# Transformer block: gated SSM, convolution and attention branches, then mixture of experts

A Trainium2 kernel in raw Bass, and a series of changes to it. Each change is traced through the code, then its result is given.

The kernel is written as one instruction stream per engine, with every cross-engine order made by a named semaphore in S. It computes modulation, an SSM branch, a convolution branch and windowed attention, merges them, and routes each token to four of 32 experts. The router turns expert counts into block numbers in qs_t, and pe, act and ve each run a loop over expert pairs with an inner loop over blocks q of 64 tokens. In a block ve builds the selection matrices SEL and SELG, pe transposes SELG into PSUM bank 5 and runs the gate, up and down products, act copies and applies sigmoids, and sp streams gate and up weights into two alternating buffers and down weights into one. Semaphores such as sel, selgt, xg, gup, sg and act count these steps per block, so each wait on them in the block loops is written as a multiple of q plus a constant.

## The inputs

The reference program's inputs, by name, type and shape:

~~~text
x: float32 [1, 256, 1024]
c: float32 [1, 1024]
ctx: float32 [1, 256, 1024]
c_ctx: float32 [1024]
w_mod: float32 [1, 1024, 6144]
b_mod: float32 [1, 6144]
norm1_g: float32 [1, 1024]
norm2_g: float32 [1, 1024]
w_in: float32 [1, 1024, 4864]
ssm_lam_re: float32 [1, 2, 16, 64]
ssm_lam_im: float32 [1, 2, 16, 64]
ssm_log_dt: float32 [1, 2, 16]
ssm_b_re: float32 [1, 2, 16, 64, 16]
ssm_b_im: float32 [1, 2, 16, 64, 16]
ssm_c_re: float32 [1, 2, 16, 16, 64]
ssm_c_im: float32 [1, 2, 16, 16, 64]
ssm_d: float32 [1, 256]
w_glu: float32 [1, 256, 256]
w_ssm_out: float32 [1, 256, 1024]
conv_w: float32 [1, 3, 256]
w_conv_out: float32 [1, 256, 1024]
q_norm_g: float32 [1, 64]
k_norm_g: float32 [1, 64]
attn_sinks: float32 [1, 8]
w_attn_out: float32 [1, 512, 1024]
w_o: float32 [1, 1024, 1024]
w_router: float32 [1, 1024, 32]
b_router: float32 [1, 32]
w_gate_up: float32 [1, 32, 1024, 2048]
b_gate_up: float32 [1, 32, 2048]
w_down: float32 [1, 32, 1024, 1024]
b_down: float32 [1, 32, 1024]
~~~

## The kernel

This version passes the check below. Parts that the changes do not touch are left out, as marked.

~~~python
from contextlib import ExitStack
import math
import numpy as np
import concourse.bass as bass
from concourse import mybir
ALU = mybir.AluOpType
ACT = mybir.ActivationFunctionType
AX = mybir.AxisListType
F32 = mybir.dt.float32
I32 = mybir.dt.int32
U32 = mybir.dt.uint32
P = 128
D = 1024
KC = D // P
T = 256
TT = T // P
GRID_W = 64
HD, NQ, NKV = 64, 8, 2
NP = NQ // NKV
SG, SH, SS = 16, 16, 64
L = 8
NCH = 2 * T // L
CCH = NCH // 2
NE, F = 32, 1024
FC = F // P
NB = 64
EPS = 1e-6
LIMIT, ALPHA = 7.0, 1.702
NEG = -1e30
BANK = 512
TWO_PI = 2 * math.pi
PI_A = 6.28125
PI_B = float(np.float32(np.floor((TWO_PI - PI_A) * 2**20) / 2**20))
PI_C = float(np.float32(TWO_PI - PI_A - PI_B))
ROUND = 1.5 * 2**23
GELU_C, GELU_S = 0.044715, 2 * math.sqrt(2 / math.pi)
V_BMOD, V_N1, V_N2, V_C, V_CCTX, V_D, V_TAPS, V_ROWS = 0, 48, 56, 64, 72, 80, 82, 88
def build(nc, x, c, ctx, c_ctx, w_mod, b_mod, norm1_g, norm2_g, w_in, ssm_lam_re, ssm_lam_im,
# ... lines 39 to 41 left out
    with ExitStack() as stack:
        def sbuf(name, width, dtype=F32):
            return stack.enter_context(nc.sbuf_tensor(name, [P, width], dtype))
# ... lines 45 to 54 left out
        silu_t = sbuf("silu", 3 * P)
        selgt_t = sbuf("selgt", 2 * T)
        act_a = sbuf("act_a", 512)
        act_t = sbuf("act_t", 512)
# ... lines 59 to 64 left out
        qs_t = stack.enter_context(nc.sbuf_tensor("qs", [1, NE + 1], I32))
        def view(t, at, pattern, /, **sizes):
            n = 1
            for v in sizes.values():
                n *= v
            names = list(sizes)
            return t[:, at:at + n].rearrange(f"p ({' '.join(names)}) -> p {pattern or ' '.join(names)}", **sizes)
        GU = [view(even_w, 0, "", k=KC, n=2 * F), view(odd_w, 0, "", k=KC, n=2 * F)]
        DN = view(down_w, 0, "", k=FC, n=D)
        X = view(toks, 0, "", t=TT, d=D)
        H2 = view(hid, 0, "", t=TT, d=D)
        CX = H2
        ZS = view(hid, 0, "", r=2, g=SG, c=NCH)
        ZR = view(even_w, 15360, "", r=2, g=SG, c=CCH)
        SCT = [even_w[:, 1024:1536], even_w[:, 1536:2048]]
        HT = view(wide, 0, "", k=KC, t=2 * T)
        H2T = view(wide, 0, "", k=KC, t=T)
        BROW = wide[:, 2048:4096]
        GS, XG, GL, UP = wide[:, 0:512], view(wide, 512, "", c=4, n=P), wide[:, 1024:1536], wide[:, 1536:2048]
        IDN, BEF, IOTA, ONES = idn_t[:, :], bef_t[:, :], iota_t[:, :], ones_t[:, :]
        SILU = view(silu_t, 0, "", k=KC, m=32)
        SELG = view(silu_t, 0, "", t=TT, m=3 * NB)
        COS, SIN = view(act_a, 320, "", t=TT, d=32), view(act_a, 384, "", t=TT, d=32)
        SEL = view(rt_t, 0, "", t=TT, n=NB)
        SELGT = view(selgt_t, 0, "", h=2, t=T)
        ACTA, ACTT = act_a, view(act_t, 0, "", c=4, n=P)
        UT = view(ut_t, 0, "", m=2, t=2 * T)
        G2ROW = ut_t
        VEC = vec_t
        MOD = view(mod_t, 0, "", w=6, k=KC, v=2)
        A1 = view(ab_t, 0, "", k=KC, v=2)
        A2 = ab_t[:, 16:24]
        LG, MK, GM, TE = (view(rt_t, 64 * i, "", t=TT, e=NE) for i in range(4))
        PM = view(rt_t, 256, "", t=TT, e=NE)
# ... lines 99 to 102 left out
        STAT = rt_t[:, 320:384]
        GT = act_a
        PAR, PAI = (view(down_w, 7808 + 160 * i, "", k=5, r=2, g=SG) for i in range(2))
        PA = view(selgt_t, 256, "", r=2, k=8, g=SG)
        QST = rt_t[:, 64:136]
        AC = view(rt_t, 160, "", b=2, n=12)
        SINKS = act_a[:, 448:456]
# ... lines 110 to 112 left out
        MZ = view(down_w, 2048, "", g=SG, j=P)
        UC = view(even_w, 0, "", g=SG, j=L, h=SH)
        YC = view(even_w, 0, "", j=L, d=T)
        U2 = view(even_w, 2048, "", g=SG, c=NCH)
        YS, YA = view(even_w, 3072, "", m=2, t=T), view(even_w, 3584, "", m=2, t=T)
        W1T = view(even_w, 4096, "", r=2, g=SG, s=P)
        TMP = [view(even_w, 4096 + 2048 * i, "", g=SG, j=L, h=SH) for i in range(2)]
        CM = view(even_w, 8192, "", r=2, g=SG, j=P)
        CMV = view(even_w, 8192, "", r=2, g=SG, j=L, h=SH)
        TZ = view(even_w, 12288, "", g=SG, j=P)
        QP = view(even_w, 14336, "", t=TT, i=NP + 1, d=P)
        BB = view(even_w, 14336, "", r=2, g=SG, z=2, h=SH)
        BBV = BB
        BP = view(even_w, 14336 + 1024, "", r=2, g=SG, h=SH)
        YCONV = view(act_t, 0, "", m=2, t=T)
        CT = view(even_w, 15872, "", r=2, g=SG, h=SH)
        BRAW = view(down_w, 5632, "", r=2, g=SG, h=SH)
        CRAW = view(down_w, 6144, "", r=2, a=2, s=P)
        LRAW = rt_t[0:SG, 0:256].rearrange("p (r s) -> p r s", r=2)
        LAM = view(act_a, 0, "", n=20, g=SG)
        POW = view(selgt_t, 0, "", r=2, k=L, g=SG)
        EXPO = view(selgt_t, 256, "", r=2, j=L, g=SG)
        SSMO = view(even_w, 4096, "", k=2, n=D)
        CONVO = view(even_w, 6144, "", k=2, n=D)
        ATTO = view(even_w, 8192, "", k=NP, n=D)
        MERG = view(even_w, 12288, "", k=KC, t=T)
        VROWS = down_w[:, 8064:8192]
        MODR = [act_t[:, :], down_w[:, 5632:6144], down_w[:, 6144:6656]]
        DG = view(odd_w, 8192, "", n=4, c=P)
        XN = view(down_w, 0, "", t=4, d=D)
        QK = view(down_w, 0, "", t=TT, h=NQ + NKV, d=HD)
        YAT = view(down_w, 0, "", i=NP, t=T)
        KCX = view(down_w, 1280, "", t=TT, h=NKV, d=HD)
        VV = view(down_w, 1536, "", c=4, d=P)
        QT = view(down_w, 2048, "", i=NP, t=T)
        KT = view(down_w, 3072, "", g=2, t=2 * T)
        PR = view(down_w, 4096, "", b=2, h=2, k=BANK)
        BCX = view(down_w, 4096, "", i=6, t=T)
        PT = view(even_w, 0, "", c=4, q=2 * P)
        GSG = view(down_w, 2048, "", b=2, s=3, t=T)
        QKG = view(down_w, 7680, "", q=2, d=HD)
        MASK = view(down_w, 6656, "", t=TT, k=BANK)
        WR = view(down_w, 7680, "", k=KC, e=NE)
        BR = down_w[:, 7936:7968]
        BDN = down_w[0:NE, 2048:3072]
        G1ROW, A2ROW, S2ROW = down_w[:, 3072:4096], down_w[:, 4096:5120], down_w[:, 5120:6144]
        WGLU = view(odd_w, 6144, "", k=2, n=T)
        names = """small x_ld ctx_ld const ssm_ld c_ld lam_ld braw_ld bmod_ld qk_ld
# ... lines 161 to 168 left out
            rt_pe ex_in ex_out mk_ok pos_pe tab qs_pe qs_ok acc0
            sel gathered selgt gs xt xg gup glu sg actm act atp at dnp yc scat shift
            dve act_s pool fin out_s ssmo_ld dgk xn_t_free""".split()
        S = {n: stack.enter_context(nc.semaphore("s_" + n)) for n in names}
        PS = stack.enter_context(nc.psum_tensor("ps", [P, 8, BANK], F32))
# ... lines 174 to 176 left out
        RA = view(odd_w, 0, "", k=KC, n=1024)
        RB = view(odd_w, 8192, "", k=KC, n=1024)
        RAM, RBM = view(odd_w, 0, "", k=4, n=2048), view(odd_w, 8192, "", k=4, n=2048)
        RAG, RBG = view(odd_w, 0, "", k=KC, s=3, n=T), view(odd_w, 8192, "", k=KC, s=3, n=T)
        @block.sync
        def _(sp):
            def load(dst, src, name):
                sp.dma_start(dst, src).then_inc(S[name], 16)
            for k in range(4):
                load(RAM[:, k, :], w_mod_v[:, k, 0:2048], "ra_ld")
            for k in range(4):
                load(RBM[:, k, :], w_mod_v[:, 4 + k, 0:2048], "rb_ld")
            sp.wait_ge(S["ra_free"], 1)
            load(RA, w_in_v[:, :, 0:1024], "ra_ld")
            sp.wait_ge(S["rb_free"], 1)
            load(view(odd_w, 8192, "", k=KC, n=768), w_in_v[:, :, 1024:1792], "rb_ld")
            for third in (1, 2):
                sp.wait_ge(*((S["bcx_pe"], 6) if third == 1 else (S["ra_free"], 2)))
                for k in range(4):
                    load(RAM[:, k, :], w_mod_v[:, k, third * 2048:(third + 1) * 2048], "ra_ld")
                sp.wait_ge(*((S["qk_pe"], TT) if third == 1 else (S["rb_free"], 2)))
                for k in range(4):
                    load(RBM[:, k, :], w_mod_v[:, 4 + k, third * 2048:(third + 1) * 2048], "rb_ld")
            for m in range(4):
                R, r = (RAG, "ra") if m % 2 == 0 else (RBG, "rb")
                sp.wait_ge(*((S[r + "_free"], 3) if m < 2 else (S["g_pe"], 4 * m - 5)))
                for s in range(3):
                    load(R[:, :, s, :], w_in_v[:, :, 1792 + s * D + m * T:1792 + s * D + (m + 1) * T], r + "_ld")
                if m == 0:
                    load(WGLU, w_glu[0].rearrange("(k p) n -> p k n", p=P), "wglu_ld")
                if m == 1:
                    sp.wait_ge(S["y_pe"], 1)
                    load(SSMO, w_ssm_out[0].rearrange("(k p) n -> p k n", p=P), "br_ld")
                    load(CONVO, w_conv_out[0].rearrange("(k p) n -> p k n", p=P), "br_ld")
                    for g in range(NKV):
                        load(ATTO[g * HD:(g + 1) * HD], w_attn_out[0, g * NP * HD:(g + 1) * NP * HD].rearrange("(i d) n -> d i n", d=HD), "br_ld")
            sp.wait_ge(S["g_pe"], 11)
            load(RA, w_o[0].rearrange("(k p) n -> p k n", p=P), "ra_ld")
            sp.wait_ge(S["merge_done"], 1)
            load(WR, w_router[0].rearrange("(k p) e -> p k e", p=P), "router_ld")
            load(BR[0:1, :], b_router, "router_ld")
            load(BDN, b_down[0], "bd_ld")
            def load_gu(par, e):
                for k in range(0, KC, 2):
                    load(GU[par][:, k:k + 2, :], w_gate_up[0, e, k * P:(k + 2) * P, :].rearrange("a (k p) n -> p (a k) n", p=P), f"gu_ld{par}")
                load(BROW[32 * par:32 * par + 1, :], b_gate_up[0, e, :], f"gu_ld{par}")
            def load_dn(e):
                for k in range(0, FC, 4):
                    load(DN[:, k:k + 4, :], w_down[0, e, k * P:(k + 4) * P, :].rearrange("a (k p) n -> p (a k) n", p=P), "dn_ld")
            sp.wait_ge(S["wo_pe"], 1)
            sp.wait_ge(S["yssm_ok"], 1)
            load_gu(0, slice(0, 1))
            sp.wait_ge(S["acc0"], 1)
            sp.wait_ge(S["h2_ok"], TT)
            sp.wait_ge(S["mk_ok"], 1)
            load_dn(slice(0, 1))
            load_gu(1, slice(1, 2))
            sp.wait_ge(S["qs_ok"], 1)
            done = sp.value_load(qs_t[0:1, 1:2], min_val=0, max_val=4 * NE)
            sp.wait_ge(S["dnp"], done)
            load_dn(slice(1, 2))
            with sp.Fori(1, NE // 2) as pair:
                for par in range(2):
                    e = pair * 2 + par
                    two_ago = sp.value_load(qs_t[0:1, bass.ds(e - 1, 1)], min_val=0, max_val=4 * NE)
                    last_one = sp.value_load(qs_t[0:1, bass.ds(e, 1)], min_val=0, max_val=4 * NE)
                    sp.wait_ge(S["gup"], two_ago * 2)
                    load_gu(par, bass.ds(e, 1))
                    sp.wait_ge(S["dnp"], last_one)
                    load_dn(bass.ds(e, 1))
            sp.wait_ge(S["fin"], 1)
            sp.dma_start(out[0].rearrange("(t p) d -> p t d", p=P), X).then_inc(S["out_s"], 16)
            sp.wait_ge(S["out_s"], 16)
        @block.tensor
        def _(pe):
            mm, tp = pe.matmul, pe.transpose
            def need(name, n=1):
                pe.wait_ge(S[name], n)
            need("const", 48)
            need("vec_ld", 16 * 7)
            tp(PS[:, 7, 0:V_ROWS], VROWS[0:V_ROWS, :], IDN[0:V_ROWS, 0:V_ROWS]).then_inc(S["vec_t"], 1)
            need("lam_ld", 64)
            for r in range(2):
                last = tp(PS[:, 6, r * SG:(r + 1) * SG], LRAW[:, r, :], IDN[0:SG, 0:SG])
            last.then_inc(S["lam_t"], 1)
            need("c_ld", 128)
            for r in range(2):
                for a in range(2):
                    last = tp(PS[:, 5, (r * 2 + a) * P:(r * 2 + a + 1) * P], CRAW[:, r, a, :], IDN)
            last.then_inc(S["ct_t"], 1)
            def modulation(third, bank):
                for k in range(KC):
                    R, r = (RAM, "ra") if k < 4 else (RBM, "rb")
                    if k % 4 == 0:
                        need(r + "_ld", (64, 144, 208)[third])
                    for q in range(4):
                        last = mm(PS[32 * q:32 * q + 32, bank, :], SILU[:, k, :], R[:, k % 4, q * BANK:(q + 1) * BANK],
                                  start=(k == 0), stop=(k == KC - 1), tile_position=(0, 32 * q))
                    if k == 3:
                        last.then_inc(S["ra_free"], 1)
                last.then_inc(S["rb_free"], 1)
            def modulation_columns(third, bank):
                need("modr_ok", third + 1)
                for cc in range(4):
                    last = tp(PS[:, bank, cc * P:(cc + 1) * P], MODR[third][:, cc * P:(cc + 1) * P], IDN)
                last.then_inc(S["modt_pe"], 1)
            need("silu2")
            modulation(0, 4)
            need("xn_ok", 4)
            for k in range(KC):
                if k >= 4:
                    need("ht_ok_a" if k % 2 == 0 else "ht_ok_v", (k - 4) // 2 + 1)
                for t in range(4):
                    last = tp(PS[:, k % 4, t * P:(t + 1) * P], XN[:, t, k * P:(k + 1) * P], IDN)
                last.then_inc(S["xnt_pe"], 1)
                if k == 3:
                    need("lam_ok"); need("ct_ok")
                    modulation_columns(0, 5)
            need("ht_ok_a", 4)
            need("ht_ok_v", 4)
            need("ra_ld", 80)
            for m in range(2):
# ... lines 299 to 307 left out
            RQ = view(odd_w, 8192, "", k=KC, n=768)
# ... lines 309 to 478 left out
            with pe.Fori(0, NE // 2) as pair:
                for par in range(2):
                    e = pair * 2 + par
                    first = pe.value_load(qs_t[0:1, bass.ds(e, 1)], min_val=0, max_val=4 * NE)
                    end = pe.value_load(qs_t[0:1, bass.ds(e + 1, 1)], min_val=1, max_val=4 * NE)
                    with pe.Fori(first, end) as q:
                        pe.wait_ge(S["sel"], q + 1)
# ... lines 486 to 489 left out
                        for h in range(2):
                            for t in range(TT):
                                last = tp(PS[:, 5, h * T + t * P:h * T + (t + 1) * P], SELG[:, t, (1 - h) * NB:(1 - h) * NB + P], IDN)
                        last.then_inc(S["selgt"], 1)
                        pe.wait_ge(S["gs"], q + 1)
                        for i in range(4):
# ... lines 496 to 499 left out
                        def gate_up(j, ks):
                            for k in ks:
                                for h in range(2):
                                    mm(PS[h * NB:(h + 1) * NB, 4 + j, :], XG[:, k % 4, (k // 4) * NB:(k // 4 + 1) * NB],
                                       GU[par][:, k, h * F + j * BANK:h * F + (j + 1) * BANK], start=(k == 0), stop=False)
                        def gate_up_bias(j):
                            for h in range(2):
                                last = mm(PS[h * NB:(h + 1) * NB, 4 + j, :], ONES[32 * par:32 * par + 1, 0:NB],
                                          BROW[32 * par:32 * par + 1, h * F + j * BANK:h * F + (j + 1) * BANK], start=False, stop=True)
                            last.then_inc(S["gup"], 1)
                        def act_turned(j, bank):
                            pe.wait_ge(S["act"], 2 * q + j + 1)
                            for i in range(2):
                                last = tp(PS[:, bank, i * P:(i + 1) * P], ACTA[:, j * T + i * P:j * T + (i + 1) * P], IDN)
                            last.then_inc(S["atp"], 1)
                        def down(j):
                            pe.wait_ge(S["at"], 2 * q + j + 1)
                            for i in range(2):
                                for hh in range(2):
                                    for h in range(2):
                                        last = mm(PS[h * NB:(h + 1) * NB, 6, :], ACTT[:, 2 * j + i, hh * NB:(hh + 1) * NB],
                                                  DN[:, hh * 4 + 2 * j + i, h * BANK:(h + 1) * BANK],
                                                  start=(j + i + hh == 0), stop=(j + i + hh == 3))
                            return last
# ... lines 524 to 539 left out
        def _(act):
            n = [0]
            def do(ins):
                n[0] += 1
                return ins.then_inc(S["act_s"], 1)
            def settle():
                act.wait_ge(S["act_s"], n[0])
            def tell(name, k=1):
                settle()
                act.sem_inc(S[name], k)
            def need(name, k=1):
                act.wait_ge(S[name], k)
            def load(dst, src, name):
                act.dma_start(dst, src).then_inc(S[name], 16)
            def copy(dst, src):
                return do(act.activation(dst, src, ACT.Copy))
# ... lines 556 to 581 left out
            def modulation_row(third, bank):
                need("rb_free", third + 1)
                copy(MODR[third], PS[:, bank, :])
                tell("modr_ok")
# ... lines 586 to 644 left out
            def probs_turned(n):
                need("pt_pe", n + 1)
                if n:
                    need("pv_pe", n)
                copy(PT[:, :, :].rearrange("p (b c) q -> p b (c q)", b=2), PS[:, 4:6, :])
                tell("pt_ok")
                need("pv_pe", n + 1)
                copy(YAT[:, n % NP, (n // NP) * P:(n // NP + 1) * P], PS[:, 6 + n % 2, 0:P])
                tell("yat_ok")
            for n_ in range(2 * NP):
                need("smax", n_ + 1)
                i = n_ % 2
                for g in range(2):
                    do(act.activation(PR[:, i, g, :], PR[:, i, g, :], ACT.Exp, bias=AC[:, i, 2 + g:3 + g], accum_out=AC[:, i, 6 + g:7 + g]))
                do(act.activation(AC[:, i, 4:6], AC[:, i, 8:10], ACT.Exp))
                tell("sexp")
                if n_:
                    probs_turned(n_ - 1)
            probs_turned(2 * NP - 1)
            need("y_pe")
            for b in range(4):
                copy(YC[0:CCH, :, b * 64:(b + 1) * 64].rearrange("p j (g h) -> p g j h", g=4), PS[0:CCH, b, :].rearrange("p (g j h) -> p g j h", g=4, j=L))
            tell("yc_ok")
            need("gelu_in")
            do(act.activation(YG[:, :], YT1[:, :], ACT.Sigmoid, scale=GELU_S))
            tell("gelu_sg")
            need("glu_pe")
            do(act.activation(YG[:, :], PS[:, 5, :], ACT.Sigmoid))
            tell("glu_ok")
            for m in range(KC):
                b = 4 * (m % 2)
                need("g_pe", 2 * m + 1)
                if m >= 2:
                    need("merg_ok", m - 1)
                do(act.activation(GSG[:, m % 2, 0:2, :], PS[:, b, :].rearrange("p (s t) -> p s t", s=2), ACT.Sigmoid))
                do(act.activation(GSG[:, m % 2, 2, :], PS[:, b + 1, 0:T], ACT.Sigmoid))
                tell("g_sg")
            for row, dst in enumerate((G1ROW, A2ROW, S2ROW, G2ROW)):
                need("row_pe", (row + 1) * KC)
                b = 4 + 2 * (row % 2)
                copy(dst[:, :].rearrange("p (b n) -> p b n", b=2), PS[:, b:b + 2, :])
                tell("row_ok")
            for t in range(TT):
                need("x1_ok", t + 1)
                do(act.activation(H2[:, t, :], X[:, t, :], ACT.Square, accum_out=STAT[:, t:t + 1]))
            tell("ss2")
            need("ss2_ok")
            do(act.activation(STAT[:, 8:10], STAT[:, 4:6], ACT.Sqrt))
            tell("sd2")
            need("h2t_pe")
            copy(H2T[:, :, :].rearrange("p (b k) t -> p b (k t)", b=4), PS[:, 0:4, :])
            tell("h2t_ok")
            need("ex_in")
            for t in range(TT):
                do(act.activation(E4[:, t, 0:4], V8[:, t, 0:4], ACT.Exp, bias=NV0[:, t:t + 1], accum_out=ESUM[:, t:t + 1]))
            tell("ex_out")
            need("qs_ok")
            with act.Fori(0, NE // 2) as pair:
                for par in range(2):
                    e = pair * 2 + par
                    first = act.value_load(qs_t[0:1, bass.ds(e, 1)], min_val=0, max_val=4 * NE)
                    end = act.value_load(qs_t[0:1, bass.ds(e + 1, 1)], min_val=1, max_val=4 * NE)
                    with act.Fori(first, end) as q:
                        act.wait_ge(S["gathered"], q + 1)
                        act.activation(GS, PS[:, 6, :], ACT.Copy).then_inc(S["gs"], 1)
                        act.wait_ge(S["selgt"], q + 1)
                        act.activation(selgt_t[:, :], PS[:, 5, :], ACT.Copy).then_inc(S["xg"], 1)
                        for j in range(2):
                            s = slice(j * T, (j + 1) * T)
                            act.wait_ge(S["glu"], 2 * q + j + 1)
                            act.activation(ACTA[:, s], GL[:, s], ACT.Sigmoid, scale=ALPHA).then_inc(S["sg"], 1)
                            act.wait_ge(S["atp"], 2 * q + j + 1)
                            act.activation(act_t[:, s], PS[:, 7 if j == 0 else 4, 0:T], ACT.Copy).then_inc(S["at"], 1)
                        act.wait_ge(S["dnp"], q + 1)
                        act.activation(GS, PS[:, 6, :], ACT.Copy).then_inc(S["yc"], 1)
        @block.gpsimd
        def _(pool):
            n = [0]
            def do(ins):
                n[0] += 1
                return ins.then_inc(S["pool"], 1)
            def settle():
                pool.wait_ge(S["pool"], n[0])
            def tell(name, k=1):
                settle()
                pool.sem_inc(S[name], k)
            def need(name, k=1):
                pool.wait_ge(S[name], k)
            def load(dst, src, name):
                pool.dma_start(dst, src).then_inc(S[name], 16)
            load(IDN, ident, "const")
            load(BEF, before, "const")
            load(IOTA, iota, "const")
            for at, v, rows in ((V_BMOD, b_mod, 48), (V_N1, norm1_g, KC), (V_N2, norm2_g, KC), (V_C, c, KC), (V_D, ssm_d, 2)):
                load(VROWS[at:at + rows, :], v.rearrange("a (k p) -> (a k) p", p=P), "vec_ld")
            load(VROWS[V_CCTX:V_CCTX + KC, :], c_ctx.rearrange("(k p) -> k p", p=P), "vec_ld")
            load(VROWS[V_TAPS:V_TAPS + 6, :], conv_w[0].rearrange("w (k p) -> (w k) p", p=P), "vec_ld")
            for r, v in enumerate((ssm_c_re, ssm_c_im)):
                for a in range(2):
                    for z in range(2):
                        load(CRAW[:, r, a, z * SS:(z + 1) * SS], v[0, z, a * 8:(a + 1) * 8].rearrange("g h s -> (g h) s"), "c_ld")
            for r, v in enumerate((ssm_b_re, ssm_b_im)):
                for z in range(2):
                    load(BRAW[z * SS:(z + 1) * SS, r, :, :], v[0, z].rearrange("g s h -> s g h"), "braw_ld")
            do(pool.memset(TZ, 0.0))
            settle()
            need("mz_ok")
            for i in range(L):
                load(TZ[i * SH:(i + 1) * SH, :, i * SH:P], MZ[0:SH, :, 0:P - i * SH], "tz_ld")
            for i in range(1, L):
                load(TZ[i * SH:(i + 1) * SH, :, 0:i * SH], MZ[SH:2 * SH, :, (L - 1 - i) * SH:(L - 1) * SH], "tz_ld")
            need("zs_ok", 2)
            need("u2_ok")
            T1, T2 = SCT
            def grow(dst, src, k, shape):
                free = [P] + shape
                n_ = int(np.prod(shape))
                names = " ".join("abc"[:len(shape)])
                t1, t2 = (t[:, 0:n_].rearrange(f"p ({names}) -> p {names}", **dict(zip("abc", shape))) for t in (T1, T2))
                do(pool.tensor_tensor(t1, PAR[:, k, :, :].unsqueeze(3).to_broadcast(free), src, ALU.mult))
                do(pool.tensor_tensor(t2, PAI[:, k, :, :].unsqueeze(3).to_broadcast(free), src[:, ::-1], ALU.mult))
                settle()
                do(pool.tensor_tensor(dst, dst, t1, ALU.add))
                settle()
                do(pool.tensor_tensor(dst, dst, t2, ALU.add))
                settle()
# ... lines 771 to 781 left out
            for s_ in range(4):
                base = CCH + 8 * s_
                C = ZS[:, :, :, carry[s_]:carry[s_] + 1]
# ... lines 785 to 799 left out
        def _(ve):
            n = [0]
            def do(ins):
                n[0] += 1
                return ins.then_inc(S["dve"], 1)
            def settle():
                ve.wait_ge(S["dve"], n[0])
            def tell(name, k=1):
                settle()
                ve.sem_inc(S[name], k)
            def need(name, k=1):
                ve.wait_ge(S[name], k)
            def tt(dst, a, b, op):
                return do(ve.tensor_tensor(dst, a, b, op))
            def ts(dst, a, s1, s2, op0, op1=ALU.bypass):
                return do(ve.tensor_scalar(dst, a, s1, s2, op0) if op1 == ALU.bypass else ve.tensor_scalar(dst, a, s1, s2, op0, op1))
            def stt(dst, a, sc, b, op0, op1):
                return do(ve.scalar_tensor_tensor(out=dst, in0=a, scalar=sc, in1=b, op0=op0, op1=op1))
            def copy(dst, src):
                return do(ve.tensor_copy(dst, src))
# ... lines 820 to 843 left out
            def modulation_columns(third, bank):
                need("modt_pe", third + 1)
                src = PS[:, bank, :].rearrange("p (c q m) -> p q c m", c=4, q=4)[:, :, :, 0:2]
                dst = MOD[:, 2 * third:2 * third + 2, :, :].rearrange("p w (a c) v -> p (w a) c v", c=4)
                bias = VEC[:, V_BMOD + 16 * third:V_BMOD + 16 * third + 16].rearrange("p (q c) -> p q c", c=4).unsqueeze(3).to_broadcast([P, 4, 4, 2])
                tt(dst, src, bias, ALU.add)
                settle()
# ... lines 851 to 858 left out
            L_ = [LAM[:, i, :] for i in range(20)]
# ... lines 860 to 894 left out
            settle()
            for ds, dc in ((72, 90), (42, 56), (20, 30), (6, 12)):
                tt(sn, sn, t2, ALU.mult)
                tt(cm, cm, t2, ALU.mult)
                settle()
                ts(sn, sn, -1.0 / ds, 1.0, ALU.mult, ALU.add)
                ts(cm, cm, -1.0 / dc, 1.0, ALU.mult, ALU.add)
                settle()
# ... lines 903 to 949 left out
            def temps(shape):
                n_ = int(np.prod(shape))
                names = " ".join("abc"[:len(shape)])
                return [s[:, 0:n_].rearrange(f"p ({names}) -> p {names}", **dict(zip("abc", shape))) for s in small]
            def powers(W):
                for have in (1, 2, 4):
                    shape = [have, SG]
                    top = [W[:, r, have - 1:have, :].to_broadcast([P] + shape) for r in range(2)]
                    cmul(W[:, 0, have:2 * have, :], W[:, 1, have:2 * have, :], W[:, 0, 0:have, :], W[:, 1, 0:have, :], top[0], top[1], temps(shape))
# ... lines 959 to 1030 left out
            HH = NQ + NKV
            QF = QK[:, :, :, :].rearrange("p t h d -> p (t h) d")
            SQ = QP[:, :, :, :].rearrange("p t i (g d) -> p (t i g) d", g=2)
            KF = KCX[:, :, :, :].rearrange("p t h d -> p (t h) d")
# ... lines 1035 to 1068 left out
            QPH = QP[:, :, :, :].rearrange("p t i (g d) -> p t (i g) d", g=2)
# ... lines 1070 to 1144 left out
            for m_ in range(KC):
# ... lines 1146 to 1155 left out
                tell("merg_ok")
            ve.sem_inc(S["merge_done"], 1)
            cols = [MOD[:, 2, :, 0], A2, MOD[:, 3, :, 0], MOD[:, 5, :, 0]]
            need("g_pe", 16)
# ... lines 1160 to 1180 left out
            for t_ in range(TT):
                stt(H2[:, t_, :], X[:, t_, :], STAT[:, 12 + t_:13 + t_], A2ROW, ALU.mult, ALU.mult)
                settle()
                tt(H2[:, t_, :], H2[:, t_, :], S2ROW, ALU.add)
                tell("h2_ok")
            need("rt_pe")
            do(ve.memset(silu_t[:, :], 0.0))
            for t_ in range(TT):
                copy(LG[:, t_, :], PS[:, 6, t_ * 64:t_ * 64 + NE])
            settle()
            for t_ in range(TT):
                do(ve.max(V8[:, t_, :], LG[:, t_, :]))
            settle()
            for t_ in range(TT):
                do(ve.max_index(I8[:, t_, :], V8[:, t_, :], LG[:, t_, :]))
                ts(NV0[:, t_:t_ + 1], V8[:, t_, 0:1], -1.0, None, ALU.mult)
            tell("ex_in")
            copy(I8F[:, :, :], I8[:, :, :])
            need("ex_out")
            do(ve.reciprocal(ERCP[:, 0:2], ESUM[:, 0:2]))
            settle()
            tt(G4[:, :, 0:4], E4[:, :, 0:4], ERCP[:, 0:2].unsqueeze(2).to_broadcast([P, TT, 4]), ALU.mult)
            settle()
            for k in range(4):
                for t_ in range(TT):
                    ts(TE[:, t_, :], IOTA[:, 0:NE], I8F[:, t_, k:k + 1], G4[:, t_, k:k + 1], ALU.is_equal, ALU.mult)
                    ts(PM[:, t_, :], IOTA[:, 0:NE], I8F[:, t_, k:k + 1], None, ALU.is_equal)
                settle()
                if k == 0:
                    copy(GM, TE)
                    copy(MK, PM)
                else:
                    tt(GM, GM, TE, ALU.add)
                    tt(MK, MK, PM, ALU.add)
                settle()
            tell("mk_ok")
            need("pos_pe")
            copy(CNT[0:NE, :], PS[0:NE, 7, 128:129])
            copy(GT[0:NE, 0:T], PS[0:NE, 7, 256:512])
            settle()
            ts(NBK[0:NE, :], CNT[0:NE, :], float(NB), 1.0, ALU.is_gt, ALU.add)
            settle()
            for k in (2, 3):
                ts(C1[0:NE, :], CNT[0:NE, :], float(k * NB), None, ALU.is_gt)
                settle()
                tt(NBK[0:NE, :], NBK[0:NE, :], C1[0:NE, :], ALU.add)
                settle()
            tell("tab")
            for t_ in range(TT):
                stt(PM[:, t_, :], PS[:, 7, t_ * 64:t_ * 64 + NE], 1.0, MK[:, t_, :], ALU.add, ALU.mult)
            settle()
            ts(PM, PM, -1.0, None, ALU.add)
            need("qs_pe")
            copy(qs_t[:, :], PS[0:1, 6, 0:NE + 1])
            need("acc0")
            tell("qs_ok")
            with ve.Fori(0, NE // 2) as pair:
                for par in range(2):
                    e = pair * 2 + par
                    first = ve.value_load(qs_t[0:1, bass.ds(e, 1)], min_val=0, max_val=4 * NE)
                    end = ve.value_load(qs_t[0:1, bass.ds(e + 1, 1)], min_val=1, max_val=4 * NE)
                    with ve.Fori(first, end) as q:
                        ve.wait_ge(S["shift"], q)
                        ve.wait_ge(S["selgt"], q)
                        for t in range(TT):
                            ve.tensor_scalar(SEL[:, t, :], IOTA[:, 0:NB], PM[:, t, bass.ds(e, 1)], None, ALU.is_equal)
                            last = ve.tensor_scalar(SELG[:, t, NB:2 * NB], IOTA[:, 0:NB], PM[:, t, bass.ds(e, 1)], GM[:, t, bass.ds(e, 1)], ALU.is_equal, ALU.mult)
                        last.then_inc(S["sel"], 1)
                        ve.wait_ge(S["sel"], q + 1)
                        ve.tensor_scalar(PM[:, :, bass.ds(e, 1)], PM[:, :, bass.ds(e, 1)], float(-NB), None, ALU.add).then_inc(S["shift"], 1)
                        ve.wait_ge(S["xt"], q + 1)
                        ve.tensor_copy(XG[:, :, :], PS[:, 7, :]).then_inc(S["xg"], 1)
                        for j in range(2):
                            s = slice(T * j, T * (j + 1))
                            ve.wait_ge(S["gup"], 2 * q + j + 1)
                            ve.tensor_scalar(GL[:, s], PS[:, 4 + j, 0::2], LIMIT, None, ALU.min).then_inc(S["glu"], 1)
                            ve.tensor_scalar(UP[:, s], PS[:, 4 + j, 1::2], LIMIT, -LIMIT, ALU.min, ALU.max).then_inc(S["actm"], 1)
                            ve.wait_ge(S["glu"], 2 * q + j + 1)
                            ve.wait_ge(S["actm"], 4 * q + 2 * j + 1)
                            ve.scalar_tensor_tensor(out=UP[:, s], in0=UP[:, s], scalar=1.0, in1=GL[:, s], op0=ALU.add, op1=ALU.mult).then_inc(S["actm"], 1)
                            ve.wait_ge(S["actm"], 4 * q + 2 * j + 2)
                            ve.wait_ge(S["sg"], 2 * q + j + 1)
                            ve.tensor_tensor(ACTA[:, s], UP[:, s], ACTA[:, s], ALU.mult).then_inc(S["act"], 1)
            blocks = ve.value_load(qs_t[0:1, NE:NE + 1], min_val=0, max_val=4 * NE)
            ve.wait_ge(S["scat"], blocks)
            for t_ in range(TT):
                ve.tensor_tensor(H2[:, t_, :].rearrange("p (b n) -> p b n", b=2), PS[:, 2 * t_:2 * t_ + 2, :], G2ROW[:, :].rearrange("p (b n) -> p b n", b=2), ALU.mult).then_inc(S["dgk"], 1)
            ve.wait_ge(S["dgk"], 4 * KC + TT)
            ve.tensor_tensor(X, X, H2, ALU.add).then_inc(S["fin"], 1)
def tables():
    tok = np.arange(T)
    n_pairs = HD // 4
    inv = (10000.0 ** (-np.arange(n_pairs, dtype=np.float32) / n_pairs)).astype(np.float32)
    ang = np.concatenate([(tok // GRID_W).astype(np.float32)[:, None] * inv, (tok % GRID_W).astype(np.float32)[:, None] * inv], axis=-1)
    far = np.abs(tok[:, None] - tok[None, :]) > 128
    return {
        "ident": np.eye(P, dtype=np.float32),
        "before": np.triu(np.ones((P, P), np.float32), 1),
        "iota": np.tile(np.arange(NB, dtype=np.float32), (P, 1)),
        "cosine": np.cos(ang).astype(np.float32),
        "sine": np.sin(ang).astype(np.float32),
        "window": np.concatenate([np.zeros((T, T)), np.where(far, NEG, 0.0)], axis=1).astype(np.float32),
    }
NAMES = """x c ctx c_ctx w_mod b_mod norm1_g norm2_g w_in ssm_lam_re ssm_lam_im ssm_log_dt ssm_b_re ssm_b_im
    ssm_c_re ssm_c_im ssm_d w_glu w_ssm_out conv_w w_conv_out q_norm_g k_norm_g attn_sinks w_attn_out w_o
    w_router b_router w_gate_up b_gate_up w_down b_down""".split()
def kernel(**inputs):
    from concourse import bacc
    from concourse.bass_utils import run_bass_kernel_spmd
    nc = bacc.Bacc("TRN2", target_bir_lowering=False, num_devices=1)
    arrays = {n: np.ascontiguousarray(inputs[n]) for n in NAMES}
    arrays.update(tables())
    args = {n: nc.dram_tensor(f"in_{n}", a.shape, mybir.dt.from_np(a.dtype), kind="ExternalInput").ap() for n, a in arrays.items()}
    out = nc.dram_tensor("out", (1, T, D), F32, kind="ExternalOutput").ap()
    build(nc, out=out, **args)
    r = run_bass_kernel_spmd(nc, [{f"in_{n}": a for n, a in arrays.items()}], core_ids=[0])
    return r.results[0]["out"]
~~~

## The check

Each version is built for the chip and then run in the instruction-level simulator with its race detector on. The run must end, and the outputs must be finite and agree with the reference within bounds. A version can fail by a data race (a PSUM bank conflict among them), a semaphore race, a deadlock, NaN or inf, wrong values, a read of memory that it has not written, or a refusal by the build. The simulator fills memory that was never written with NaN and refuses most reads of bytes that still belong to an earlier tile.

## Change 1, to the kernel above

~~~diff
--- before.py
+++ after.py
@@ -232,14 +232,14 @@
             load_dn(slice(0, 1))
             load_gu(1, slice(1, 2))
             sp.wait_ge(S["qs_ok"], 1)
-            done = sp.value_load(qs_t[0:1, 1:2], min_val=0, max_val=4 * NE)
+            done = sp.value_load(qs_t[0:1, 1:2], min_val=1, max_val=4 * NE)
             sp.wait_ge(S["dnp"], done)
             load_dn(slice(1, 2))
             with sp.Fori(1, NE // 2) as pair:
                 for par in range(2):
                     e = pair * 2 + par
-                    two_ago = sp.value_load(qs_t[0:1, bass.ds(e - 1, 1)], min_val=0, max_val=4 * NE)
-                    last_one = sp.value_load(qs_t[0:1, bass.ds(e, 1)], min_val=0, max_val=4 * NE)
+                    two_ago = sp.value_load(qs_t[0:1, bass.ds(e - 1, 1)], min_val=1, max_val=4 * NE)
+                    last_one = sp.value_load(qs_t[0:1, bass.ds(e, 1)], min_val=1, max_val=4 * NE)
                     sp.wait_ge(S["gup"], two_ago * 2)
                     load_gu(par, bass.ds(e, 1))
                     sp.wait_ge(S["dnp"], last_one)
@@ -707,7 +707,7 @@
                     with act.Fori(first, end) as q:
                         act.wait_ge(S["gathered"], q + 1)
                         act.activation(GS, PS[:, 6, :], ACT.Copy).then_inc(S["gs"], 1)
-                        act.wait_ge(S["selgt"], q + 1)
+                        act.wait_ge(S["selgt"], q + 2)
                         act.activation(selgt_t[:, :], PS[:, 5, :], ACT.Copy).then_inc(S["xg"], 1)
                         for j in range(2):
                             s = slice(j * T, (j + 1) * T)
@@ -1234,14 +1234,16 @@
             copy(qs_t[:, :], PS[0:1, 6, 0:NE + 1])
             need("acc0")
             tell("qs_ok")
+            ve.sem_inc(S["shift"], 1)
+            ve.sem_inc(S["selgt"], 1)
             with ve.Fori(0, NE // 2) as pair:
                 for par in range(2):
                     e = pair * 2 + par
                     first = ve.value_load(qs_t[0:1, bass.ds(e, 1)], min_val=0, max_val=4 * NE)
                     end = ve.value_load(qs_t[0:1, bass.ds(e + 1, 1)], min_val=1, max_val=4 * NE)
                     with ve.Fori(first, end) as q:
-                        ve.wait_ge(S["shift"], q)
-                        ve.wait_ge(S["selgt"], q)
+                        ve.wait_ge(S["shift"], q + 1)
+                        ve.wait_ge(S["selgt"], q + 1)
                         for t in range(TT):
                             ve.tensor_scalar(SEL[:, t, :], IOTA[:, 0:NB], PM[:, t, bass.ds(e, 1)], None, ALU.is_equal)
                             last = ve.tensor_scalar(SELG[:, t, NB:2 * NB], IOTA[:, 0:NB], PM[:, t, bass.ds(e, 1)], GM[:, t, bass.ds(e, 1)], ALU.is_equal, ALU.mult)
@@ -1261,7 +1263,7 @@
                             ve.wait_ge(S["actm"], 4 * q + 2 * j + 2)
                             ve.wait_ge(S["sg"], 2 * q + j + 1)
                             ve.tensor_tensor(ACTA[:, s], UP[:, s], ACTA[:, s], ALU.mult).then_inc(S["act"], 1)
-            blocks = ve.value_load(qs_t[0:1, NE:NE + 1], min_val=0, max_val=4 * NE)
+            blocks = ve.value_load(qs_t[0:1, NE:NE + 1], min_val=1, max_val=4 * NE)
             ve.wait_ge(S["scat"], blocks)
             for t_ in range(TT):
                 ve.tensor_tensor(H2[:, t_, :].rearrange("p (b n) -> p b n", b=2), PS[:, 2 * t_:2 * t_ + 2, :], G2ROW[:, :].rearrange("p (b n) -> p b n", b=2), ALU.mult).then_inc(S["dgk"], 1)
~~~

The change has ve add one to S["shift"] and S["selgt"] before its expert loop, raises by one the in-loop waits of ve and act on them, and sets min_val to 1 in four value_load calls. Two things are to be checked: whether every wait on S["selgt"] and S["shift"] counts the added increment, and whether every qs_t entry so loaded is at least 1.

S["shift"] gets one increment per block from ve's update of PM, and S["selgt"] one per block from pe's last `tp` of SELG. The two `ve.sem_inc` lines add one to each before ve's loop. Before block q they therefore reach q + 1 once blocks 0 to q - 1 are done, which is what ve's raised waits ask; in block 0 the added one meets them. Act's q + 2 is the added one plus q + 1 from pe, so block q's transposes are included. Pe's first increment stands behind S["sel"], which ve raises inside the loop, after its own `sem_inc`. All three waits count the extra one.

The four loads read entry 1, entries `e - 1` and `e` for e from 2 to 31, and entry 32. Entry 0 is read only as `first`, with min_val still 0. NBK is a comparison plus 1.0, at least one block per expert, and `Fori(first, end)` takes entries e and e + 1 as an expert's bounds. Entry n is thus at least n, and the `end` loads already declare 1 for entries 1 to 32.

Verdict: it passes the check.

Result: the version passed the check.

## Change 2, on top of change 1

~~~diff
--- before.py
+++ after.py
@@ -1242,8 +1242,8 @@
                     first = ve.value_load(qs_t[0:1, bass.ds(e, 1)], min_val=0, max_val=4 * NE)
                     end = ve.value_load(qs_t[0:1, bass.ds(e + 1, 1)], min_val=1, max_val=4 * NE)
                     with ve.Fori(first, end) as q:
-                        ve.wait_ge(S["shift"], q + 1)
-                        ve.wait_ge(S["selgt"], q + 1)
+                        ve.wait_ge(S["shift"], q)
+                        ve.wait_ge(S["selgt"], q)
                         for t in range(TT):
                             ve.tensor_scalar(SEL[:, t, :], IOTA[:, 0:NB], PM[:, t, bass.ds(e, 1)], None, ALU.is_equal)
                             last = ve.tensor_scalar(SELG[:, t, NB:2 * NB], IOTA[:, 0:NB], PM[:, t, bass.ds(e, 1)], GM[:, t, bass.ds(e, 1)], ALU.is_equal, ALU.mult)
~~~

The change lowers ve's two waits at the top of each block from q + 1 to q on S["shift"] and S["selgt"], keeping the single increments before the loop. Two things are to be checked: whether the previous block's update of PM is ordered before block q's reads of PM, and whether pe's transposes of the previous SELG are ordered before ve overwrites it.

With the one added before the loop, S["shift"] at q needs only the updates of blocks 0 to q - 2. The update of PM in block q - 1 is a ve instruction, and so are the reads in block q. Between them ve issues nine more: the copy into XG and four for each j. It also waits on S["actm"] for 4(q - 1) + 4, counted by later ve instructions. The wait on S["actm"], met by instructions that ve issues after the update of PM, covers that update too, so the reads see the update.

S["selgt"] at q likewise covers pe's transposes only through block q - 2. In block q - 1 ve passed `ve.wait_ge(S["sg"], 2 * q + j + 1)`, whose count comes from act's sigmoid of that block. Act issues it after `act.wait_ge(S["selgt"], q + 2)`, which in block q - 1 is q + 1: the added one and q increments from pe, so the transposes of blocks 0 to q - 1. These have read SELG before ve overwrites it, and in block 0 there is nothing earlier to protect.

Verdict: it passes the check.

Result: the version passed the check.

## Change 3, to the kernel above

~~~diff
--- before.py
+++ after.py
@@ -1240,8 +1240,8 @@
                     first = ve.value_load(qs_t[0:1, bass.ds(e, 1)], min_val=0, max_val=4 * NE)
                     end = ve.value_load(qs_t[0:1, bass.ds(e + 1, 1)], min_val=1, max_val=4 * NE)
                     with ve.Fori(first, end) as q:
-                        ve.wait_ge(S["shift"], q)
-                        ve.wait_ge(S["selgt"], q)
+                        ve.wait_ge(S["shift"], q + 1)
+                        ve.wait_ge(S["selgt"], q + 1)
                         for t in range(TT):
                             ve.tensor_scalar(SEL[:, t, :], IOTA[:, 0:NB], PM[:, t, bass.ds(e, 1)], None, ALU.is_equal)
                             last = ve.tensor_scalar(SELG[:, t, NB:2 * NB], IOTA[:, 0:NB], PM[:, t, bass.ds(e, 1)], GM[:, t, bass.ds(e, 1)], ALU.is_equal, ALU.mult)
~~~

The change raises ve's two waits at the top of each block, on S["shift"] and S["selgt"], from q to q + 1. Two things are to be checked: whether S["shift"] can reach q + 1 before ve issues block q's update of PM, and whether S["selgt"] can reach q + 1 before ve's increment of S["sel"] for block q.

In the first block q is 0, so ve's first wait asks S["shift"] for 1. The increment comes from ve's own `ve.tensor_scalar(PM[:, :, bass.ds(e, 1)], ...)`, one per block, placed below this wait in the same loop body. Ve issues in program order, so the update of block 0 is held behind a wait that only this update can meet. S["shift"] stays at 0 and ve holds itself.

The next wait asks S["selgt"] for 1. Pe adds that at its last `tp` of SELG in block 0, behind `pe.wait_ge(S["sel"], q + 1)`. S["sel"] is raised by the last `tensor_scalar` that writes SELG, below both of ve's waits. This is a second circle, ve for pe and pe for ve; the one on S["shift"] is met first because its line stands first.

With S["sel"] at 0, pe stops before any of block 0's transposes. Act stops at `act.wait_ge(S["gathered"], q + 1)` and sp at `sp.wait_ge(S["dnp"], done)`, so no engine can move and the run deadlocks.

Verdict: it deadlocks.

Result: the version deadlocked.

~~~text
DeadlockException: Deadlock detected!
simulate(): machine quiescent with 39 timeline(s) still parked — deadlock:
  core 0 I-140: parked on SemWait { wait: SyncWait { sync_type: semaphore, id: 234, ant_name: Some("s_dnp"), wait_mode: sem_ge_reg, wait_value: None, wait_reg: Some("SP_tmp_load_qs_130") }, receive_overhead_ns: 0 }
  core 0 I-1451: parked on DeviceAcquire { device: Engine { engine: PE, component: WAIT_STAGE }, role: OTHER, parts: DeviceParts { mask: 65535, mode: 0 } }
  core 0 I-1451: parked on SemWait { wait: SyncWait { sync_type: semaphore, id: 221, ant_name: Some("s_sel"), wait_mode: sem_ge_reg, wait_value: None, wait_reg: Some("PE_tmp_1448") }, receive_overhead_ns: 29 }
  core 0 I-1452: parked on DeviceAcquire { device: Engine { engine: PE, component: WAIT_STAGE }, role: OTHER, parts: DeviceParts { mask: 65535, mode: 0 } }
[cut]
~~~
